# A change to a kernel

A Trainium2 kernel in raw Bass. Each change is traced through the code before it is run; then its result is given, and at the end why.

## The inputs

From the reference program:

~~~python
D_MODEL = 2048
BATCH = 1
SEQ = 256
DEPTH = 1
N_BRANCH = 4
BRANCH_W = 1024
POOL_W = BRANCH_W
POOL_WINDOWS = (2, 4, 8, 16)
POOL_GROUPS = len(POOL_WINDOWS)
POOL_GW = POOL_W // POOL_GROUPS
SGU_W = BRANCH_W
SGU_HEADS = 8
SGU_HD = SGU_W // SGU_HEADS
CHUNK = 128
N_Q_HEADS = 16
N_KV_HEADS = 2
Q_PER_KV = N_Q_HEADS // N_KV_HEADS
HEAD_DIM = 64
ATTN_W = N_Q_HEADS * HEAD_DIM
KV_W = N_KV_HEADS * HEAD_DIM
WINDOW = 128
BLOCK = 128
NUM_BUCKETS = 32
MAX_DISTANCE = 128
CONV_W = BRANCH_W
CONV_K = 31
ALPHA = (2 * DEPTH) ** 0.25
BETA = (8 * DEPTH) ** -0.25
LN_EPS = 1e-5
IN_SPLITS = (POOL_W, POOL_W,
             SGU_W, SGU_W, SGU_W,
             ATTN_W, KV_W, KV_W, ATTN_W,
             2 * CONV_W, CONV_W,
             N_BRANCH * D_MODEL)
D_IN = sum(IN_SPLITS)
SPLIT_POINTS = [int(p) for p in np.cumsum(IN_SPLITS)[:-1]]
GRID_W = 64
CTX_LEN = 256
HEAD_DIM_2 = 128
N_GROUPS = 4
HEADS_PER_GROUP = D_MODEL // (N_GROUPS * HEAD_DIM_2)
Q_BLOCK = 128
def setup_inputs(seed=0):
    out = dict(first_inputs(seed))
    for name, value in second_inputs(seed + 1).items():
        if name != "x":
            out[name + "_2"] = value
    return out
def setup_inputs(seed=0):
    import zlib
    import numpy as np
    out = dict(_drawn_inputs(seed))
    spreads = {}
    factors = {'pool_scale': 6.865,
     'sgu_ln_g': 8.0,
     'sgu_ln_b': 8.0,
     'sgu_b': 5.784,
     'attn_sinks': 8.0,
     'rel_bias': 6.721,
     'conv_b': 8.0,
     'conv_ln_g': 8.0,
     'conv_ln_b': 8.0,
     'g_attn_2': 8.0,
     'g_ffn_2': 4.424,
     'na_rpb_2': 8.0,
     'gqa_gq_2': 8.0,
     'gqa_gk_2': 8.0,
     'mla_gq_2': 8.0,
     'mla_gkv_2': 8.0,
     'diff_lq1_2': 3.697,
     'diff_lk1_2': 3.157,
     'diff_lq2_2': 5.384,
     'diff_lk2_2': 8.0,
     'diff_gsub_2': 8.0,
     'g_final_2': 2.735}
    for name, (base, spread) in spreads.items():
        noise = np.random.default_rng([zlib.crc32(name.encode()), seed]).standard_normal(out[name].shape)
        drawn = base * np.exp(spread * noise) if base else spread * noise
        out[name] = jnp.asarray(drawn.astype(out[name].dtype))
    for name, factor in factors.items():
        out[name] = (out[name] * factor).astype(out[name].dtype)
    return out
~~~

## The kernel

This version passes the check below. Parts that the changes do not touch are left out, as marked.

~~~python
import math
from contextlib import ExitStack
import numpy as np
import concourse.bass as bass
from concourse import mybir
F32 = mybir.dt.float32
F32R = mybir.dt.float32r
ALU = mybir.AluOpType
ACT = mybir.ActivationFunctionType
AX = mybir.AxisListType.X
BASE = 16512
KB = 1024
# ... lines 13 to 21 left out
XT, CT, ALL = (0, 1), (2, 3), (0, 1, 2, 3)
class Marks:
    def __init__(self):
        self.value, self.count, self.seen = {}, {}, set()
    def inc(self, sem, *key, by=1):
        n = self.count.get(id(sem), 0) + by
        self.count[id(sem)] = n
        assert key not in self.seen, key
        self.seen.add(key)
        assert self.value.get(key, (sem, n)) == (sem, n), key
        self.value[key] = (sem, n)
        return sem, by
# ... lines 34 to 43 left out
        self.eng, self.marks, self.dry, self.upto = eng, marks, dry, {}
    def wait_ge(self, *key):
        if self.dry:
            return
        sem, n = self.marks.value[key]
        if self.upto.get(id(sem), 0) < n:
            self.upto[id(sem)] = n
            self.eng.wait_ge(sem, n)
# ... lines 52 to 75 left out
        row, col = (t // 64).astype(np.float32), (t % 64).astype(np.float32)
# ... lines 77 to 84 left out
def flat(ap):
    return ap.rearrange("p a b -> p (a b)")
def f32(ap):
    return ap.bitcast(F32)
class Strip:
    def __init__(self, name, src, kts, ncols, stat, tbs, evac):
        self.name, self.src, self.kts, self.ncols = name, src, kts, ncols
        self.stat, self.tbs, self.evac = stat, tbs, evac
def program(nc, I, out):
    ctx = ExitStack()
    with ctx:
        sems = {}
        def S(name):
            if name not in sems:
                sems[name] = ctx.enter_context(nc.semaphore(name))
            return sems[name]
        def at(name, off, shape, dt=F32):
            assert off % 32 == 0
            return nc.alloc_sbuf_tensor_at(name, shape, dt, offset=BASE + off)
# ... lines 104 to 110 left out
        oFY = o; o += 16 * KB
        oMG = o; o += 16 * KB
        oR1 = o; o += 26 * KB
# ... lines 114 to 123 left out
        sg = at("sg", oSG, [128, 2, 512])
        acc = at("acc", oAC, [128, 2, 512])
        small_at = [oSM]
        def small(name, shape, dt=F32):
            n = 4
            for s in shape[1:]:
                n *= s
            t = at(name, small_at[0], shape, dt)
# ... lines 132 to 138 stand in the diff
        rope_off = small_at[0]
        ropeA = small("ropeA", [128, 2, 2, 128])
# ... lines 141 to 146 left out
        rs = small("rs", [128, 24])
# ... lines 148 to 153 left out
        acx = small("acx", [128, 2, 16])
# ... lines 155 to 158 left out
        scr_x1 = dram("scr_x1", [128, 2, 2048])
# ... lines 160 to 185 left out
        glT = at("glT", oR1 + 8 * KB, [128, 8, 286])
        d_o = at("d_o", oR1, [128, 8, 256])
# ... lines 188 to 200 left out
        x1 = at("x1", oR2, [128, 2, 2048])
        lnr = [at("lnr0", oS1, [128, 2048]), at("lnr1", oSW, [128, 2048])]
        hch = at("hch", oFY, [128, 16, 256], F32R)
# ... lines 204 to 211 stand in the diff
        rt = at("rt", oR1 + 24 * KB, [128, 512])
        pps = [at("pp", oR1 + 20 * KB, [128, 2, 512]), at("ppb", oS1, [128, 2, 512])]
# ... lines 214 to 220 left out
        gq_q = at("gq_q", M1, [128, 2, 4, 128])
# ... lines 222 to 238 left out
        x2 = at("x2", oMG, [128, 2, 2048])
        gta = at("gta", oSW, [128, 2, 512])
        x2p = at("x2p", M0, [128, 2, 2048])
        sqj = at("sqj", oFY + 2 * KB, [128, 2, 512])
        gst = at("gst", oEX, [16, 2, 128])
        fh, fl = at("fh", oFX, [128, 16, 256], F32R), at("fl", oFX + 16 * KB, [128, 16, 256], F32R)
# ... lines 245 to 251 stand in the diff
        gfx = at("gfx", oSG, [128, 2, 512])
        gfy = at("gfy", oFX, [128, 2, 2048])
        col, rows_of, r = {}, [], 0
        for name, src, n in (("c", I["c_2"].rearrange("a (r p) -> (a r) p", p=128), 16),
                             ("cc", I["c_ctx_2"].rearrange("(r p) -> r p", p=128), 16),
                             ("ga", I["g_attn_2"].rearrange("a (r p) -> (a r) p", p=128), 16),
                             ("gf", I["g_ffn_2"].rearrange("a (r p) -> (a r) p", p=128), 16),
                             ("cb", I["conv_b"].rearrange("a (r p) -> (a r) p", p=128), 8),
                             ("sb", I["sgu_b"][0], 8),
# ... lines 261 to 266 left out
        def pcol(name, k=0, n=1):
            return par[:, col[name] + k:col[name] + k + n]
        strips, by_name = [], {}
        def strip(name, src, kts, ncols, stat, tbs, evac, need=(), ktneed=None):
# ... lines 271 to 324 left out
        def win2(name, c0, n, tbs, evac, ktneed=None):
            strip(name, W2[:, c0:c0 + n], range(16), n, st2, tbs, evac, ktneed=ktneed)
        CTN = (("hcT", 1, 7), ("sq1", 1))
        win2("nkc", 512, 512, CT, ("copy", lambda tb: flat(na_k[:, tb, :, :]), CTN), lambda kt, tb: ("hcl", 1, kt // 2))
        win2("nvc", 1024, 512, CT, ("copy", lambda tb: na_v[:, tb, :], ()))
        win2("nq", 0, 512, XT, ("copy", lambda tb: flat(na_q[:, tb, :, :]), (("hxT", 7),)),
# ... lines 331 to 337 stand in the diff
        win2("dfk", 3904, 512, ALL, ("copy", lambda tb: flat(df_k[:, tb, :, :]), (("pv", "gq", 2), ("pv", "gq", 3))))
        win2("dfq", 3392, 512, XT, ("copy", lambda tb: flat(df_q[:, tb, :, :]), ()))
# ... lines 340 to 400 left out
        E = {s.name: s.end for s in strips}
# ... lines 402 to 432 left out
        slots = [(0, 1) if len(rows) == 2 else (p % 2,) for p, (_, rows, _) in enumerate(pieces)]
# ... lines 434 to 445 left out
        B = {}
# ... lines 447 to 456 left out
        B["glT"] = [E["dg1"] + 2 + f // 2 for f in range(8)]
# ... lines 458 to 464 stand in the diff
        B["qk"] = [E["q1"] + 2 + f for f in range(5)]
        B["heads"] = [E["cg1"] + 6 + 10 * g for g in range(4)]
        B["yC"] = [E["bD3"] + 1 + f for f in range(4)]
# ... lines 468 to 474 stand in the diff
        B["gq"] = [E["gkv"] + 10, E["gkv"] + 12, E["gkv"] + 15, E["gkv"] + 17]
# ... lines 476 to 489 left out
        M = Marks()
        bank_of, sum_beat = {}, {}
        def side(*key):
            return banks[bank_of.get(key, 4)]
        def main_ps(s, tb):
            return banks[main_bank[s.name, tb]][:, 0:s.ncols]
        M = Marks()
        bank_of = {}
        def side(*key):
            return banks[bank_of.get(key, 4)]
# ... lines 500 to 527 left out
        def pool(eng, dry):
            W = Waits(eng, M, dry)
            beat = [0]
            def until(b):
                while beat[0] < b:
                    yield
            def power(t, n, *key):
                W.wait_ge("var", *key)
                eng.tensor_tensor(t, t, mhalf[:, 0:n], ALU.pow).then_inc(*M.inc(S("rstd"), "rstd", *key))
# ... lines 537 to 657 left out
            def na_bias():
                for h in range(4):
                    yield from until(B["na"][h] - 4 if h < 2 else B["na"][h - 2] + 2)
                    n = h % 2
                    if h < 2:
                        W.wait_ge("scr_x1")
                        W.wait_ge("hxT", 7)
                        W.wait_ge("scr_na", 1)
                    else:
                        W.wait_ge("biased", h - 2, 1)
                    for r in range(4):
                        src = bass.AP(tensor=scr_na.tensor, offset=(h * 15 + 7 - r) * 128 + 63,
                                      ap=[[60 * 128 - 1, 64], [128, 4], [1, 64]])
                        eng.dma_start(nab[n][(r % 2) * 64:(r % 2) * 64 + 64, r // 2, :, :], src) \
                            .then_inc(*M.inc(S(f"nab_in{n}"), "nab", h, r, by=16))
# ... lines 673 to 691 left out
                        power(sx[:, 10 + x:11 + x], 1, "df", h, x)
            def out2():
                yield from until(E["o0"])
                W.wait_ge("pv", "ml", 3)
                W.wait_ge("scr_x1")
                eng.dma_start(x2[:, :, :], scr_x1).then_inc(*M.inc(S("x2_in"), "x2", by=16))
            def gates():
                for r in range(2):
                    yield from until(B["gT"][r] + 1)
                    W.wait_ge("gst", r)
                    eng.dma_start(scr_gate[r].rearrange("(c p) -> c p", p=128), gst[:, r, :]) \
                        .then_inc(*M.inc(S("gate_out"), "gate", r, by=16))
# ... lines 704 to 739 left out
        def act(eng, dry):
# ... lines 741 to 743 left out
            def until(b):
                while beat[0] < b:
                    yield
            def copy(dst, src):
                return eng.activation(dst, src, ACT.Copy)
# ... lines 749 to 859 left out
            def qk1():
                for k in range(5):
                    yield from until(B["qk"][k] + 1)
                    for i in range(2):
                        f = 2 * k + i
                        W.wait_ge("qkT", f)
                        dst = q_n[:, :, f, :] if f < 8 else kd[:, :, f - 8, :, :].rearrange("p t a b -> p t (a b)")
                        copy(dst, side("qkT", f)[:, 0:256].rearrange("p (t c) -> p t c", t=2)) \
                            .then_inc(*M.inc(S("qk1"), "qk", f))
            def heads1(g):
# ... lines 870 to 874 left out
                for bq in range(2):
                    for hh in range(4):
                        p = pb[:, hh, 0:128] if bq == 0 else pb[:, hh, 128:384]
                        n = 4 * bq + hh
                        eng.activation(p, p, ACT.Exp, bias=sx[:, 1, n:n + 1], scale=1.0,
                                       accum_out=sx[:, 2, n:n + 1]).then_inc(*M.inc(S("exp1"), "exp1", g, bq, hh))
# ... lines 881 to 887 stand in the diff
                            W.wait_ge("pv1", 0, g)
                        elif g >= 2:
                            W.wait_ge("pv1", 1, g - 2)
                        elif u == 0:
                            W.wait_ge("yT", "D", 3)
# ... lines 893 to 909 stand in the diff
                    W.wait_ge("ctn", tb)
                    if tb:
# ... lines 912 to 919 stand in the diff
                for tb in range(2):
                    yield from until(B["x1"] + 3 + 2 * tb)
                    W.wait_ge("x1", tb)
                    W.wait_ge(*(("sq1", 0) if tb else ("csq", 1)))
# ... lines 924 to 930 stand in the diff
                    n, r = len(src), src[0].shape[1]
                    W.wait_ge("T", key, i)
                    copy(dst, side("T", key, i)[0:r, 0:n * 128].rearrange("p (t c) -> p t c", t=n)) \
                        .then_inc(*M.inc(S("heads_T"), "Tc", key, i))
            def attend(c, h, b, scale, dst, bias=False):
# ... lines 936 to 939 left out
                for x in range(2):
                    src = pp[:, x, :] if bias else side("lg", c, h, x)[:, :]
# ... lines 942 to 1014 left out
            def ot_high():
                for h in range(8):
                    yield from until(B["ot"][h])
                    W.wait_ge("acc", "dfv", 3)
# ... lines 1019 to 1032 stand in the diff
                    W.wait_ge("rstd", "rms3", tb)
# ... lines 1034 to 1036 left out
            def hidden():
                for s in range(11):
                    for c in range(2):
                        yield from until(E[f"fu{s}"] + 2 + c)
                        W.wait_ge("idT", s, c)
                        if s >= 6:
                            W.wait_ge("acc", "wd03", 1)
# ... lines 1044 to 1092 left out
        def dve(eng, dry):
# ... lines 1094 to 1097 left out
            def until(b):
                while beat[0] < b:
                    yield
# ... lines 1101 to 1129 left out
            def ada_end(p):
                yield from until(sum_beat[p] + 1)
# ... lines 1132 to 1140 stand in the diff
                def ev(ins, step="ev"):
# ... lines 1142 to 1311 left out
            def sgu():
                for k in range(4):
                    tb, hp = k // 2, k % 2
# ... lines 1315 to 1322 left out
            def conv():
# ... lines 1324 to 1326 left out
                eng.memset(glT[:, :, 0:30], 0.0).then_inc(*M.inc(S("conv_zero"), "conv_zero"))
# ... lines 1328 to 1330 left out
                W.wait_ge("glT", 7)
                W.wait_ge("cw")
                for k in range(31):
                    for f in range(8):
# ... lines 1335 to 1350 stand in the diff
                    y = d_y[:, tb, s * 512:(s + 1) * 512]
# ... lines 1352 to 1355 left out
                    W.wait_ge("ev", f"ds{s}", tb)
                    tt(y, y, d_g[:, tb, s * 512:(s + 1) * 512], ALU.mult).then_inc(*M.inc(S("conv_out_dve"), "y_d", k))
            def heads1(g):
# ... lines 1359 to 1388 left out
                ts(sx[:, 1, :], sx[:, 0, :], -1.0, None, ALU.mult).then_inc(*M.inc(S("soft1"), "neg1", g))
# ... lines 1390 to 1392 left out
                W.wait_ge("exp1", g)
# ... lines 1394 to 1400 stand in the diff
                    ob = side("pv1", g)[:, 256 * bq:256 * bq + 256].rearrange("p (h d) -> p h d", h=4)
                    ri = sx[:, 4, 4 * bq:4 * bq + 4].unsqueeze(2).broadcast_to([128, 4, 64])
                    od = pb[:, bq, 0:256].rearrange("p (h d) -> p h d", h=4)
                    tt(od, ob, ri, ALU.mult).then_inc(*M.inc(S("soft1"), "od1", g, bq))
                for bq in range(2):
                    cg = c_g[:, bq, 256 * g:256 * g + 256]
                    W.wait_ge("od1", g, bq)
# ... lines 1408 to 1440 stand in the diff
                    W.wait_ge("mod", row, 3)
                W.wait_ge("exb_free", 4)
                for x in range(2):
                    stt(acx[:, x, :], mod[:, 1 + 2 * x, :], 1.0, pcol("ga", 0, 16), ALU.add, ALU.mult) \
                        .then_inc(*M.inc(S("acx"), "acx", x))
                for tb in range(2):
# ... lines 1447 to 1466 stand in the diff
                    W.wait_ge("stz", 3, tb)
                    eng.bn_aggr(mvz[:, tb, :], flat(stz[:, tb, :, :])).then_inc(*M.inc(S("ln_dve"), "mvz", tb))
# ... lines 1469 to 1472 left out
                for tb in range(2):
                    W.wait_ge("rstd", "ln1", tb)
                    for c in range(2):
# ... lines 1476 to 1478 left out
                        stt(x, x, mvz[:, tb, 0:1], lnr[0][:, cs], ALU.subtract, ALU.mult) \
                            .then_inc(*M.inc(S("x1"), "x1a", tb, c))
                        W.wait_ge("x1a", tb, c)
                        stt(x, x, rs[:, 2 + tb:3 + tb], lnr[1][:, cs], ALU.mult, ALU.add) \
                            .then_inc(*M.inc(S("x1"), "x1c", tb, c))
                    M.value["x1", tb] = M.value["x1c", tb, 1]
                yield from until(B["x1"] + 6)
# ... lines 1486 to 1498 stand in the diff
                s1 = cs[:, 1, 0:hd].unsqueeze(1).broadcast_to([128, g, hd])
# ... lines 1500 to 1681 left out
            def norm2():
                e = E["o3"]
                def power_in(tb):
                    W.wait_ge("sq2", 3, tb)
                    eng.tensor_reduce(rs[:, 16 + tb:17 + tb], smx[:, 0, 0, 4 * tb:4 * tb + 4], AX, ALU.add) \
# ... lines 1687 to 1706 stand in the diff
                    tt(fl[:, 4 * q:4 * q + 4, cs], sg[:, q % 2, :].rearrange("p (k c) -> p k c", k=4),
                       f32(fh[:, 4 * q:4 * q + 4, cs]), ALU.subtract).then_inc(*M.inc(S("hT_dve"), "h2l", tb, q))
# ... lines 1709 to 1711 left out
                for n in range(4):
# ... lines 1713 to 1726 stand in the diff
                            power_in(1)
            def hidden():
                for s in range(11):
                    for c in range(2):
# ... lines 1731 to 1733 left out
                        tt(flat(idl[:, kt:kt + 2, :]), side("idT", s, c)[:, :], f32(flat(idh[:, kt:kt + 2, :])),
                           ALU.subtract).then_inc(*M.inc(S("hidden_lo"), "idl", s, c))
            def final():
                for tb in XT:
# ... lines 1738 to 1743 left out
                    W.wait_ge("rstd", "rms3", tb)
                    W.wait_ge("gx", 2, tb)
                    r = rs[:, 22 + tb:23 + tb]
                    ts(gfy[:, tb, 1024:1536], gfy[:, tb, 1024:1536], r, None, ALU.mult) \
# ... lines 1748 to 1754 stand in the diff
                lo(kp)
# ... lines 1756 to 1788 left out
        def pe(eng, dry):
# ... lines 1790 to 1792 left out
            def until(b):
                while beat[0] < b:
                    yield
            def take(key, freed, last, hold=0):
                b = min(busy, key=lambda b: (busy[b], b))
                assert busy[b] <= beat[0], (key, beat[0], busy)
                busy[b] = max(last, hold)
                if b in owner:
                    W.wait_ge(*owner[b])
                owner[b] = freed
                bank_of[key] = b
                return banks[b]
            def mm(dst, l, r, start=True, stop=True):
                return eng.matmul(dst, l, r, start=start, stop=stop)
            def tr(dst, src):
                n = src.shape[0]
                return eng.transpose(dst, src, ident[0:n, 0:n])
# ... lines 1810 to 1915 left out
            def sgu():
                for j in range(4):
                    tb, hp = j // 2, j % 2
# ... lines 1919 to 1926 left out
            def conv():
                for f in range(8):
                    yield from until(B["glT"][f])
                    ps = take(("glT", f), ("glc", f), B["glT"][f] + 1)
                    W.wait_ge("ev", "dg1", 1)
                    for tb in range(2):
                        ins = tr(ps[:, tb * 128:(tb + 1) * 128], d_n[:, tb, f * 128:(f + 1) * 128])
                    ins.then_inc(*M.inc(S("side"), "glT", f))
                for j in range(4):
# ... lines 1936 to 1942 stand in the diff
            def qk1():
# ... lines 1944 to 1952 left out
            def heads1(g):
                u, b = g % 2, B["heads"][g]
                pb, pt = pbs[u], pts[u]
                for hp in range(2):
                    yield from until(b + hp)
                    for i in range(2):
# ... lines 1959 to 1964 left out
                        mm(ps[:, 128:384], q_n[off:off + 64, 1, fb, :],
# ... lines 1966 to 1982 stand in the diff
                        vk = slice(kv * 64, kv * 64 + 64)
                        o1, o2 = bo[:, hh * 64:hh * 64 + 64], bo[:, 256 + hh * 64:256 + hh * 64 + 64]
                        W.wait_ge("pt1", g, hp, i)
                        mm(o1, pt[:, i, 0:128], vv[:, 0, vk])
# ... lines 1987 to 1993 stand in the diff
                    ps = take((key + "T", *kp_key, kp), (freed, *kp_key, kp), b[kp] + 1)
                    for e in ready:
                        W.wait_ge(*e)
# ... lines 1997 to 2015 stand in the diff
                    yield from until(b + i // 2)
# ... lines 2017 to 2021 left out
                    ins.then_inc(*M.inc(S("side"), "T", key, i))
# ... lines 2023 to 2066 left out
            def diff(h):
# ... lines 2068 to 2084 left out
                bo = take(("dfo", h), ("dfc", h), b + 6)
# ... lines 2086 to 2098 left out
            def gates():
                for r in range(2):
                    row = 6 + r
                    yield from until(B["gT"][r])
                    ps = take(("gT", r), ("gst", r), B["gT"][r] + 1)
                    for n in range(4):
                        W.wait_ge("mod", row, n)
# ... lines 2106 to 2120 stand in the diff
                    for c in range(2):
                        yield from until(E[f"fu{s}"] + 1 + c)
                        ps = take(("idT", s, c), ("idl", s, c), E[f"fu{s}"] + 2 + c)
                        W.wait_ge("ev", f"fu{s}", 1)
# ... lines 2125 to 2130 left out
            chains = [small_start(), mixer(), rows_T(("yT", "A"), B["yA"], a_in, ("yl", "A"), ("grp", 3)), sgu(),
# ... lines 2132 to 2141 stand in the diff
                      *[attend("na", h, B["na"][h], lambda x, h=h: [(na_q[:, x, h, :], na_k[:, :, h, :])],
# ... lines 2143 to 2216 left out
~~~

## The check

Each version is built for the chip and then run in the instruction-level simulator with its race detector on. The run must end, and the outputs must be finite and agree with the reference within bounds. A version can fail by a data race, a semaphore race, a deadlock, NaN or inf, wrong values, a read of memory that it has not written, or a refusal by the build. The simulator fills memory that was never written with NaN and refuses most reads of bytes that still belong to an earlier tile.

## Change 1, to the kernel above

~~~diff
--- before.py
+++ after.py
@@ -132,7 +132,6 @@
             small_at[0] += -(-n // 32) * 32
             return t
         ident = small("ident", [128, 128])
-        ones = small("ones", [128, 128])
         par = small("par", [128, 112])
         mod = small("mod", [128, 8, 16])
         brow = small("brow", [128, 512])
@@ -204,8 +203,7 @@
         hcl = at("hcl", oFY + 16 * KB, [128, 16, 256], F32R)
         ctn = at("ctn", oR1, [128, 2048])
         sqt = at("sqt", oR1 + 8 * KB, [128, 2048])
-        dgc = at("dgc", oR1 + 16 * KB, [128, 128])
-        dgx = at("dgx", oR1, [128, 2, 128])
+        x1s = at("x1s", oMG, [128, 2, 2048])
         hxh, hxl = mh, ml
         ot = at("ot", oSW, [128, 8, 256])
         nab = [at(f"nab{i}", oR2 + (12 + 2 * i) * KB, [128, 2, 4, 64]) for i in range(2)]
@@ -245,7 +243,6 @@
         sil = at("sil", oFY, [128, 2, 512])
         hn = at("hn", oFY + 4 * KB, [128, 2, 512])
         gtf = at("gtf", oFY + 8 * KB, [128, 4, 512])
-        dgf = at("dgf", oFY, [128, 2, 128])
         idh = at("idh", oR1, [128, 24, 256], F32R)
         idl = at("idl", oR1 + 24 * KB, [128, 24, 256], F32R)
         gfin = at("gfin", oS1, [128, 2048])
@@ -331,7 +328,7 @@
              lambda kt, tb: ("hxl", kt // 2))
         win2("nk", 512, 512, XT, ("copy", lambda tb: flat(na_k[:, tb, :, :]), ()))
         win2("nv", 1024, 512, XT, ("copy", lambda tb: na_v[:, tb, :], ()))
-        win2("gq", 1536, 512, XT, ("copy", lambda tb: flat(gq_q[:, tb, :, :]), (("scr_x1",),)))
+        win2("gq", 1536, 512, XT, ("copy", lambda tb: flat(gq_q[:, tb, :, :]), (("scr_x1",), ("x1s", 1))))
         win2("gkv", 2048, 512, ALL, ("copy", lambda tb: flat(gq_kv[:, tb, :, :]), ()))
         win2("mlq", 2560, 512, XT, ("copy", lambda tb: ml_q[:, tb, :], (("pv", "na", 2), ("pv", "na", 3))))
         win2("mlc", 3072, 320, ALL, ("copy", lambda tb: ml_c[:, tb, :], ()))
@@ -458,7 +455,7 @@
         B["taps"] = E["dg1"] + 7
         TAPS = 2.25
         B["cb"] = B["taps"] + int(248 / TAPS) + 1
-        B["dy"] = [B["cb"] + 6 + f for f in range(4)]
+        B["dy"] = [B["cb"] + 4 + f for f in range(4)]
         B["ln_d"] = B["dy"][3] + 2
         B["swish"] = [B["ln_d"] + 10 + f for f in range(4)]
         B["yD"] = [B["swish"][3] + 4 + f for f in range(4)]
@@ -468,7 +465,7 @@
         B["mT"] = [E["gC3"] + 1 + f // 2 for f in range(6)] + [E["bC3"] + 2, E["bC3"] + 3]
         B["hc"] = [E["bC3"] + 6, E["bC3"] + 18]
         B["x1"] = E["wo3"] + 1
-        B["hx"] = [E["wo3"] + 10 + k for k in range(8)]
+        B["hx"] = [E["wo3"] + 11 + k for k in range(8)]
         B["naT"] = E["nq"] + 4, E["nk"] + 3
         B["na"] = [E["nv"] + 3 + 3 * h for h in range(4)]
         B["gqT"] = E["gq"] + 5, E["gkv"] + 8
@@ -881,7 +878,7 @@
                 W.wait_ge("sink1", g)
                 eng.activation(sx[:, 3, :], sx[:, 3, :], ACT.Exp).then_inc(*M.inc(S("exp1"), "exp1", g))
                 for hp in range(2):
-                    yield from until(b + 5 + hp)
+                    yield from until(b + 6 + hp)
                     for i in range(2):
                         W.wait_ge("pT1", g, hp, i)
                         if hp:
@@ -893,17 +890,29 @@
                         else:
                             W.wait_ge("sgu", 3)
                         copy(pt[:, i, :], side("pT1", g, hp, i)[:, 0:384]).then_inc(*M.inc(S("pT1"), "pt1", g, hp, i))
-            def hT_high(key, b, hi_, w, *free):
+            def affine(dst, src, key, kt, Ac, Bc):
+                n = src.shape[1] // 4 if key[0] == "h2t" else src.shape[1] // 2
+                for k in range(src.shape[1] // n):
+                    ins = eng.activation(dst[:, k * n:(k + 1) * n], src[:, k * n:(k + 1) * n], ACT.Identity,
+                                         bias=Bc[:, kt + k:kt + k + 1], scale=Ac[:, kt + k:kt + k + 1])
+                ins.then_inc(*M.inc(S("hT_aff"), *key))
+            def hT_high(key, b, Ac, Bc, hi_, w, *free):
+                c0, n = w[1], w[2]
                 for kp in range(8):
                     yield from until(b[kp] + 1)
                     if kp == 0:
                         for k in free:
                             W.wait_ge(*k)
-                    g = kp % 2
+                    else:
+                        W.wait_ge(key + "h", *w[0], kp - 1)
+                    if kp >= 2:
+                        W.wait_ge(key + "l", *w[0], kp - 2)
+                    g = sg[:, kp % 2, 0:2 * n]
+                    W.wait_ge(key + "T", *w[0], kp)
+                    affine(g, side(key + "T", *w[0], kp)[:, 0:2 * n], (key + "t", *w[0], kp), 2 * kp, Ac, Bc)
                     W.wait_ge(key + "t", *w[0], kp)
-                    c0, n = w[1], w[2]
-                    copy(hi_[:, 2 * kp:2 * kp + 2, c0:c0 + n],
-                         sg[:, g, 0:2 * n].rearrange("p (k c) -> p k c", k=2)).then_inc(*M.inc(S("hT_hi"), key + "h", *w[0], kp))
+                    copy(hi_[:, 2 * kp:2 * kp + 2, c0:c0 + n], g.rearrange("p (k c) -> p k c", k=2)) \
+                        .then_inc(*M.inc(S("hT_hi"), key + "h", *w[0], kp))
             def context():
                 for tb in range(2):
                     yield from until(B["hc"][tb])
@@ -912,8 +921,14 @@
                         W.wait_ge("var", "hc", 0)
                     eng.activation(sqt[:, :], ctn[:, :], ACT.Square, accum_out=rs[:, 1:2]) \
                         .then_inc(*M.inc(S("squares"), "csq", tb))
-                    yield from hT_high("hc", [B["hc"][tb] + 4 + k for k in range(8)], hch, ((tb,), tb * 128, 128),
-                                       ("mT", 7), ("acc", "bC3", 1))
+                    yield from until(B["hc"][tb] + 2)
+                    W.wait_ge("rstd", "hc", tb)
+                    W.wait_ge("csq", tb)
+                    eng.activation(ctn[:, :], ctn[:, :], ACT.Copy, scale=rs[:, 2:3]).then_inc(*M.inc(S("scaled"), "ctns", tb))
+                    yield from hT_high("hc", [B["hc"][tb] + 4 + k for k in range(8)], acx[:, 1, :], mod[:, 2, :], hch,
+                                       ((tb,), tb * 128, 128), ("mT", 7), ("acc", "bC3", 1), ("acx", 1),
+                                       ("ev", "bC3", 0), ("ev", "bC3", 1),
+                                       *((("hcl", 0, 6), ("hcl", 0, 7)) if tb else ()))
             def norm1():
                 yield from until(B["x1"])
                 yield from until(B["x1"] + 2)
@@ -924,7 +939,14 @@
                     eng.activation(sqt[:, :], x1[:, tb, :], ACT.Square, accum_out=rs[:, 4 + tb:5 + tb]) \
                         .then_inc(*M.inc(S("squares"), "sq1", tb))
                 eng.dma_start(scr_x1, x1[:, :, :]).then_inc(*M.inc(S("scr_x1"), "scr_x1", by=16))
-                yield from hT_high("hx", B["hx"], hxh, ((), 0, 256), ("acc", "wo3", 1))
+                for tb in range(2):
+                    yield from until(B["x1"] + 7 + tb)
+                    W.wait_ge("rstd", "rms1", tb)
+                    W.wait_ge("mT", 7)
+                    eng.activation(x1s[:, tb, :], x1[:, tb, :], ACT.Copy, scale=rs[:, 6 + tb:7 + tb]) \
+                        .then_inc(*M.inc(S("scaled"), "x1s", tb))
+                yield from hT_high("hx", B["hx"], acx[:, 0, :], mod[:, 0, :], hxh, ((), 0, 256), ("acc", "wo3", 1),
+                                   ("acx", 0), ("hcl", 1, 6), ("hcl", 1, 7))
             def in_place(key, b, blocks):
                 for i, (src, dst) in enumerate(blocks):
                     yield from until(b + 1 + i // 2)
@@ -1019,14 +1041,39 @@
                     W.wait_ge("o", "na" if h < 4 else "gq", h % 4)
                     copy(oh[:, h, :], ot[:, h, :]).then_inc(*M.inc(S("oT_hi"), "oTh", h))
             def norm2():
-                for tb in XT:
-                    for q in range(4):
-                        yield from until(B["h2"][tb] + 1 + q // 2)
-                        W.wait_ge("acc", "o3", 1)
-                        W.wait_ge("h2t", tb, q)
-                        copy(fh[:, 4 * q:4 * q + 4, tb * 128:(tb + 1) * 128],
-                             sg[:, q % 2, :].rearrange("p (k c) -> p k c", k=4)) \
-                            .then_inc(*M.inc(S("hT_hi"), "h2h", tb, q))
+                e = E["o3"]
+                def scale(tb):
+                    W.wait_ge("rstd", "rms2", tb)
+                    W.wait_ge("ev0", "o3", tb)
+                    for n in range(4):
+                        ks = slice(n * 512, n * 512 + 512)
+                        eng.activation(x2p[:, tb, ks], x2[:, tb, ks], ACT.Copy, scale=rs[:, 18 + tb:19 + tb]) \
+                            .then_inc(*M.inc(S("scaled"), "x2s", tb, n))
+                def quarter(tb, q):
+                    g = sg[:, q % 2, :]
+                    W.wait_ge("acf")
+                    W.wait_ge("ev", "o3", tb)
+                    if (tb, q) >= (0, 2):
+                        W.wait_ge("h2l", *divmod(4 * tb + q - 2, 4))
+                    W.wait_ge("h2T", tb, q)
+                    affine(g, side("h2T", tb, q)[:, :], ("h2t", tb, q), 4 * q, acx[:, 0, :], mod[:, 4, :])
+                    W.wait_ge("acc", "o3", 1)
+                    W.wait_ge("h2t", tb, q)
+                    copy(fh[:, 4 * q:4 * q + 4, tb * 128:(tb + 1) * 128], g.rearrange("p (k c) -> p k c", k=4)) \
+                        .then_inc(*M.inc(S("hT_hi"), "h2h", tb, q))
+                yield from until(e)
+                scale(0)
+                quarter(0, 0)
+                quarter(0, 1)
+                yield from until(e + 1)
+                quarter(0, 2)
+                quarter(0, 3)
+                yield from until(e + 2)
+                scale(1)
+                for h in range(2):
+                    yield from until(e + 3 + h)
+                    quarter(1, 2 * h)
+                    quarter(1, 2 * h + 1)
             def final():
                 for tb in XT:
                     yield from until(closed["wd13", tb] + 1)
@@ -1132,9 +1179,10 @@
                 _, rows, n = pieces[p]
                 W.wait_ge("ada_sum", p)
                 for m, row in enumerate(rows):
-                    eng.tensor_copy(mod[:, row, 4 * n:4 * n + 4], side("ada_sum", p)[:, 4 * m:4 * m + 4]) \
+                    eng.tensor_reduce(mod[:, row, 4 * n:4 * n + 4],
+                                      side("ada_sum", p, m)[:, :].rearrange("p (q t) -> p q t", q=4), AX, ALU.add) \
                         .then_inc(*M.inc(S("mod"), "mod", row, n))
-                M.value["mods", p] = M.value["mod", rows[-1], n]
+                    M.value["mods", p, m] = M.value["mod", row, n]
             def evacuate(s, tb):
                 kind, n, ps = s.evac[0], s.ncols, main_ps(s, tb)
                 g = sg[:, tb % 2, 0:n]
@@ -1335,16 +1383,12 @@
                         yield from until(B["taps"] + int((8 * k + f) / TAPS))
                         w, d = cw[:, f, k:k + 1], d_o[:, f, :]
                         if k == 0:
-                            ins = ts(d, glT[:, f, k:k + 256], w, None, ALU.mult)
+                            ins = ts(d, glT[:, f, k:k + 256], w, pcol("cb", f), ALU.mult, ALU.add)
                         else:
                             W.wait_ge("tap", k - 1, f)
                             ins = stt(d, glT[:, f, k:k + 256], w, d, ALU.mult, ALU.add)
                         ins.then_inc(*M.inc(S("conv_taps"), "tap", k, f))
                 M.value["taps",] = M.value["tap", 30, 7]
-                yield from until(B["cb"])
-                for f in range(8):
-                    W.wait_ge("tap", 30, f)
-                    ts(d_o[:, f, :], d_o[:, f, :], pcol("cb", f), None, ALU.add).then_inc(*M.inc(S("conv_taps"), "cb", f))
                 for k in range(4):
                     yield from until(B["swish"][k] + 1)
                     tb, s = k // 2, k % 2
@@ -1394,7 +1438,7 @@
                 tt(sx[:, 2, :], sx[:, 2, :], sx[:, 3, :], ALU.add).then_inc(*M.inc(S("soft1"), "sum1", g))
                 W.wait_ge("sum1", g)
                 eng.reciprocal(sx[:, 4, :], sx[:, 2, :]).then_inc(*M.inc(S("soft1"), "rec1", g))
-                yield from until(b + 7)
+                yield from until(b + 9)
                 W.wait_ge("rec1", g)
                 W.wait_ge("pv1", 1, g)
                 for bq in range(2):
@@ -1408,33 +1452,16 @@
                     W.wait_ge("ev", "cg1", 1)
                     ins = tt(cg, cg, pb[:, bq, 0:256], ALU.mult)
                 ins.then_inc(*M.inc(S("soft1"), "out1", g))
-            def hT(key, b, Ac, Bc, hi_, lo_, w, *free):
-                for kp in range(9):
-                    if kp < 8:
-                        yield from until(b[kp] + 1)
-                        if kp == 0:
-                            for e in free:
-                                W.wait_ge(*e)
-                        if kp >= 2:
-                            W.wait_ge(key + "l", *w[0], kp - 2)
-                        W.wait_ge(key + "T", *w[0], kp)
-                        n = w[2]
-                        for k in range(2):
-                            kt = 2 * kp + k
-                            ins = ts(sg[:, kp % 2, k * n:(k + 1) * n], side(key + "T", *w[0], kp)[:, k * n:(k + 1) * n],
-                                     Ac[:, kt:kt + 1], Bc[:, kt:kt + 1], ALU.mult, ALU.add)
-                        ins.then_inc(*M.inc(S("hT_dve"), key + "t", *w[0], kp))
-                    if kp:
-                        q = kp - 1
-                        W.wait_ge(key + "h", *w[0], q)
-                        c0, n = w[1], w[2]
-                        tt(lo_[:, 2 * q:2 * q + 2, c0:c0 + n], sg[:, q % 2, 0:2 * n].rearrange("p (k c) -> p k c", k=2),
-                           f32(hi_[:, 2 * q:2 * q + 2, c0:c0 + n]), ALU.subtract) \
-                            .then_inc(*M.inc(S("hT_dve"), key + "l", *w[0], q))
+            def hT_low(key, b, hi_, lo_, w):
+                c0, n = w[1], w[2]
+                for kp in range(8):
+                    yield from until(b[kp] + 2)
+                    W.wait_ge(key + "h", *w[0], kp)
+                    tt(lo_[:, 2 * kp:2 * kp + 2, c0:c0 + n], sg[:, kp % 2, 0:2 * n].rearrange("p (k c) -> p k c", k=2),
+                       f32(hi_[:, 2 * kp:2 * kp + 2, c0:c0 + n]), ALU.subtract) \
+                        .then_inc(*M.inc(S("hT_dve"), key + "l", *w[0], kp))
             def variance(src, n, div, eps, dst, *key):
                 ts(dst, src, 1.0 / div, eps, ALU.mult, ALU.add).then_inc(*M.inc(S("var"), "var", *key))
-            def diagonal(dst, r, *key):
-                ts(dst, ident[:, :], r, None, ALU.mult).then_inc(*M.inc(S("diag"), "diag", *key))
             def context():
                 yield from until(B["hc"][0])
                 for row in range(4):
@@ -1447,20 +1474,9 @@
                     yield from until(B["hc"][tb])
                     W.wait_ge("csq", tb)
                     if tb:
-                        W.wait_ge("diag", "hc", 0)
+                        W.wait_ge("ctns", 0)
                     variance(rs[:, 1:2], 1, 2048, EPS_RMS, rs[:, 2:3], "hc", tb)
-                    yield from until(B["hc"][tb] + 1)
-                    W.wait_ge("rstd", "hc", tb)
-                    if tb:
-                        W.wait_ge("hcT", 0, 7)
-                    else:
-                        W.wait_ge("out1", 3)
-                        W.wait_ge("pT1", 3, 1, 1)
-                        W.wait_ge("pT1", 2, 1, 1)
-                    diagonal(dgc[:, :], rs[:, 2:3], "hc", tb)
-                    yield from hT("hc", [B["hc"][tb] + 4 + k for k in range(8)], acx[:, 1, :], mod[:, 2, :], hch, hcl,
-                                  ((tb,), tb * 128, 128), ("acx", 1), ("ev", "bC3", 0), ("ev", "bC3", 1),
-                                  *((("hcl", 0, 7),) if tb else ()))
+                    yield from hT_low("hc", [B["hc"][tb] + 4 + k for k in range(8)], hch, hcl, ((tb,), tb * 128, 128))
             def norm1():
                 yield from until(B["x1"])
                 for tb in range(2):
@@ -1486,13 +1502,7 @@
                 for tb in range(2):
                     W.wait_ge("sq1", tb)
                     variance(rs[:, 4 + tb:5 + tb], 1, 2048, EPS_RMS, rs[:, 6 + tb:7 + tb], "rms1", tb)
-                yield from until(B["x1"] + 7)
-                W.wait_ge("hcT", 1, 7)
-                for tb in range(2):
-                    W.wait_ge("rstd", "rms1", tb)
-                    diagonal(dgx[:, tb, :], rs[:, 6 + tb:7 + tb], "rms1", tb)
-                yield from hT("hx", B["hx"], acx[:, 0, :], mod[:, 0, :], hxh, hxl,
-                              ((), 0, 256), ("hcl", 1, 7), ("hcl", 1, 6))
+                yield from hT_low("hx", B["hx"], hxh, hxl, ((), 0, 256))
             def rope(x, cs, d, key, *ready):
                 g, hd = x.shape[1], d // 2
                 tmp = rt[:, 0:g * d].rearrange("p (g d) -> p g d", g=g)
@@ -1687,20 +1697,6 @@
                         .then_inc(*M.inc(S("norm_dve"), "sum2", tb))
                     W.wait_ge("sum2", tb)
                     variance(rs[:, 16 + tb:17 + tb], 1, 2048, EPS_RMS, rs[:, 18 + tb:19 + tb], "rms2", tb)
-                def diag(tb):
-                    W.wait_ge("rstd", "rms2", tb)
-                    diagonal(dgf[:, tb, :], rs[:, 18 + tb:19 + tb], "rms2", tb)
-                def quarter(tb, q):
-                    W.wait_ge("acf")
-                    W.wait_ge("ev", "o3", 1)
-                    if (tb, q) >= (0, 2):
-                        W.wait_ge("h2l", *divmod(4 * tb + q - 2, 4))
-                    W.wait_ge("h2T", tb, q)
-                    for k in range(4):
-                        kt, ks = 4 * q + k, slice(k * 128, (k + 1) * 128)
-                        ins = ts(sg[:, q % 2, ks], side("h2T", tb, q)[:, ks], acx[:, 0, kt:kt + 1], mod[:, 4, kt:kt + 1],
-                                 ALU.mult, ALU.add)
-                    ins.then_inc(*M.inc(S("hT_dve"), "h2t", tb, q))
                 def low_quarter(tb, q):
                     cs = slice(tb * 128, (tb + 1) * 128)
                     W.wait_ge("h2h", tb, q)
@@ -1713,14 +1709,9 @@
                     W.wait_ge("mod", 4, n)
                     W.wait_ge("mod", 5, n)
                 stt(acx[:, 0, :], mod[:, 5, :], 1.0, pcol("gf", 0, 16), ALU.add, ALU.mult).then_inc(*M.inc(S("acx"), "acf"))
-                diag(0)
                 for tb in XT:
                     for h in range(2):
                         yield from until(B["h2"][tb] + 1 + h)
-                        if (tb, h) == (0, 1):
-                            diag(1)
-                        quarter(tb, 2 * h)
-                        quarter(tb, 2 * h + 1)
                         low_quarter(tb, 2 * h)
                         low_quarter(tb, 2 * h + 1)
                         if (tb, h) == (0, 0):
@@ -1748,7 +1739,6 @@
                         .then_inc(*M.inc(S("result"), "scaled3", tb))
                     stt(gfy[:, tb, 1536:2048], x2[:, tb, 1536:2048], r, gfin[:, 1536:2048], ALU.mult, ALU.mult) \
                         .then_inc(*M.inc(S("result"), "result", tb, 1))
-            eng.memset(ones[:, :], 1.0).then_inc(*M.inc(S("ones"), "ones"))
             eng.memset(mhalf[:, :], -0.5).then_inc(*M.inc(S("ones"), "half"))
             for kp in range(4):
                 xT(kp)
@@ -1936,7 +1926,7 @@
                     tb, fp = j // 2, j % 2
                     yield from until(B["dy"][j])
                     ps = take(("dyT", j), ("dyc", j), B["dy"][j] + 1)
-                    W.wait_ge("cb", 7)
+                    W.wait_ge("taps")
                     for f in range(4):
                         ins = tr(ps[:, f * 128:(f + 1) * 128], d_o[:, 4 * fp + f, tb * 128:(tb + 1) * 128])
                     ins.then_inc(*M.inc(S("side"), "dyT", j))
@@ -1966,17 +1956,17 @@
                            kd[off:off + 64, :, kv, :, :].rearrange("p t a b -> p t (a b)")) \
                             .then_inc(*M.inc(S("side"), "lg1", g, hp, i))
                 for hp in range(2):
-                    yield from until(b + 4 + hp)
+                    yield from until(b + 5 + hp)
                     W.wait_ge("exp1", g)
                     for i in range(2):
-                        ps = take(("pT1", g, hp, i), ("pt1", g, hp, i), b + 5 + hp)
+                        ps = take(("pT1", g, hp, i), ("pt1", g, hp, i), b + 6 + 2 * hp)
                         for c in range(3):
                             ins = tr(ps[:, c * 128:(c + 1) * 128], pb[:, 2 * hp + i, c * 128:(c + 1) * 128])
                         ins.then_inc(*M.inc(S("side"), "pT1", g, hp, i))
                 for hp in range(2):
-                    yield from until(b + 5 + hp)
+                    yield from until(b + 7 + hp)
                     if hp == 0:
-                        bo = take(("pv1", g), ("od1", g, 1), b + 7)
+                        bo = take(("pv1", g), ("od1", g, 1), b + 9)
                     for i in range(2):
                         hh = 2 * hp + i
                         kv = (4 * g + hh) // 8
@@ -1987,7 +1977,7 @@
                         mm(o2, pt[:, i, 128:256], vv[:, 0, vk], True, False)
                         ins = mm(o2, pt[:, i, 256:384], vv[:, 1, vk], False, True)
                     ins.then_inc(*M.inc(S("side"), "pv1", hp, g))
-            def scaled_T(key, b, kp_key, freed, src, dg, tbs, *ready):
+            def scaled_T(key, b, kp_key, freed, src, tbs, *ready):
                 nb = len(tbs)
                 for kp in range(8):
                     yield from until(b[kp])
@@ -1997,19 +1987,17 @@
                     for k in range(2):
                         for x, tb in enumerate(tbs):
                             kt = 2 * kp + k
-                            ins = mm(ps[:, (nb * k + x) * 128:(nb * k + x + 1) * 128], src(tb)[:, kt * 128:(kt + 1) * 128],
-                                     dg(tb))
+                            ins = tr(ps[:, (nb * k + x) * 128:(nb * k + x + 1) * 128], src(tb)[:, kt * 128:(kt + 1) * 128])
                     ins.then_inc(*M.inc(S("side"), key + "T", *kp_key, kp))
             def h2_T():
                 for tb in XT:
                     yield from until(B["h2"][tb])
                     for q in range(4):
                         ps = take(("h2T", tb, q), ("h2t", tb, q), B["h2"][tb] + 1 + q // 2)
-                        W.wait_ge("diag", "rms2", tb)
-                        W.wait_ge("ev", "o3", tb)
+                        W.wait_ge("x2s", tb, q)
                         for k in range(4):
                             kt = 4 * q + k
-                            ins = mm(ps[:, k * 128:(k + 1) * 128], x2[:, tb, kt * 128:(kt + 1) * 128], dgf[:, tb, :])
+                            ins = tr(ps[:, k * 128:(k + 1) * 128], x2p[:, tb, kt * 128:(kt + 1) * 128])
                         ins.then_inc(*M.inc(S("side"), "h2T", tb, q))
             def in_place(key, b, blocks, *ready):
                 for i, src in enumerate(blocks):
@@ -2106,15 +2094,15 @@
                     tr(ps[0:16, 0:128], mod[:, row, :]).then_inc(*M.inc(S("side"), "gT", r))
             def ada_sum(p):
                 yield from until(ada_beat[p] + 4)
-                while min(busy.values()) > beat[0]:
+                two = len(slots[p])
+                while sorted(busy.values())[two - 1] > beat[0]:
                     yield
-                two = len(slots[p])
                 sum_beat[p] = beat[0]
-                ps = take(("ada_sum", p), ("mods", p), beat[0] + 1)
                 W.wait_ge("ada", p, 15, two - 1)
                 for m in range(two):
+                    ps = take(("ada_sum", p, m), ("mods", p, m), beat[0] + 1)
                     for q in range(4):
-                        ins = mm(ps[:, 4 * m + q:4 * m + q + 1], acc[:, slots[p][m], q * 128:(q + 1) * 128], ones[:, 0:1])
+                        ins = tr(ps[:, q * 128:(q + 1) * 128], acc[:, slots[p][m], q * 128:(q + 1) * 128])
                 ins.then_inc(*M.inc(S("side"), "ada_sum", p))
             def hidden():
                 for s in range(11):
@@ -2132,10 +2120,9 @@
                       rows_T(("yT", "B"), B["yB"], u_n, ("yl", "B"), ("sgu_out", 3)), conv(),
                       rows_T(("yT", "D"), B["yD"], d_y, ("yl", "D"), ("y_d", 3)), qk1(), *[heads1(g) for g in range(4)],
                       rows_T(("yT", "C"), B["yC"], c_g, ("yl", "C"), ("out1", 3), ("out1", 2)), merged_T(),
-                      *[scaled_T("hc", [B["hc"][tb] + 4 + k for k in range(8)], (tb,), "hct", lambda t: ctn,
-                                 lambda t: dgc[:, :], (0,), ("diag", "hc", tb), ("ctn", tb)) for tb in range(2)],
-                      scaled_T("hx", B["hx"], (), "hxt", lambda tb: x1[:, tb, :],
-                               lambda tb: dgx[:, tb, :], XT, ("diag", "rms1", 1), ("x1", 1)),
+                      *[scaled_T("hc", [B["hc"][tb] + 4 + k for k in range(8)], (tb,), "hct", lambda t: ctn, (0,),
+                                 ("ctns", tb)) for tb in range(2)],
+                      scaled_T("hx", B["hx"], (), "hxt", lambda tb: x1s[:, tb, :], XT, ("x1s", 1)),
                       in_place("naq", B["naT"][0], [[na_q[:, tb, h, :] for tb in XT] for h in range(4)], ("ea", "nq", 1)),
                       in_place("nak", B["naT"][1], [[na_k[:, tb, h, :] for tb in ALL] for h in range(4)],
                                ("ea", "nk", 1), ("ea", "nkc", 3)),
~~~

### Trace

1. The diff in order.
- `ones` goes, so later `small` offsets move down 512 bytes.
- `dgc`, `dgx` and `dgf` go. `x1s` [128,2,2048] fp32 appears at `oMG`.
- The `gq` evacuation also waits `("x1s", 1)`.
- `B["dy"]` is 2 earlier and `B["hx"]` 1 later.
- `heads1`: the `pT1` copies, transposes, `pv1` and `od1` move later.
- The affine of `hT` moves from DVE to ACT (`affine`, `hT_high`). DVE keeps `hT_low`.
- ACT scales `ctn` in place and writes `x1s` and `x2p`. PE uses plain transposes instead of products with diagonals.
- `ada_sum` becomes transposes into one or two banks plus `tensor_reduce`.
- The conv bias folds into tap 0, and `dyT` waits `taps`.

2. `ada_sum` arithmetic. Bank m holds at [p, q*128+t] the value `acc[t, slot, q*128+p]`. The reduce over t of [128,4,128] gives [128,4], the four columns `4*n:4*n+4` of `mod`, which equals the old column sums. Each bank gets 512 fp32 = 2 KiB, one bank. The DVE reduce has one PSUM input and an SBUF output, both legal.

3. `ada_sum` banks. With `two` = 2, the loop yields until the second smallest `busy` is at most the beat, so both `take` calls satisfy the assert. Each owner `("mods", p, m)` gets a value inside the `m` loop. `ada_sum` is incremented only on the last transpose. MATMULs complete in program order by the Trainium skill on TensorE, so that mark covers bank 0 too. Whether another chain takes a bank later in the same beat depends on left-out chain order.

4. Conv. Tap 0 is `ts(d, glT.., w, pcol("cb", f), mult, add)`: two [P,1] scalars. `par` is fp32; the dtype of `cw` is on a left-out line. The bias is added once, before the accumulating taps, so the sum is equal up to rounding. `M.value["taps",]` is tap 30 of f = 7, the last increment. The last tap is due at `taps` + int(247/2.25) = +109. `B["cb"]` is +111 and `dy[0]` is +115, so the producer is issued before the waiting beat.

5. `heads1`. Could the later beats form a cycle?
- PE transposes hp = 0 at b+5 and hp = 1 at b+6. ACT copies at b+6 and b+7.
- The hp = 1 copy waits `pv1 0 g`, which PE issues at b+7 after `pt1 g 0`. PE issues hp = 1's `pv1` at b+8, and DVE scales at b+9.
- The hp = 1 transpose banks stay busy to b+8, after the PE instruction that their copies need.
- Heads are 10 beats apart, so the next head starts at b+10. No cycle shows here.

6. Context scaling. ACT squares `ctn` (`csq`), waits `rstd hc tb` and `csq tb`, and writes `ctn` in place with `ctns`. PE waits `("ctns", tb)`. DVE overwrites `rs[:, 2:3]` for tb = 1 only after `ctns 0`, its last reader. The removed waits `out1 3` and `pT1 ..` guarded `dgc`, which no longer exists. The `ctn` reload for tb = 1 is left out.

7. `hT_high` on `sg`. For kp = 0 and 1 of tb = 1 the slots are free by `hcl 0 6` and `hcl 0 7`; for kp >= 2 by the mark kp-2. `acx 1` follows the DVE waits on rows 0 to 3 of `mod`, so `mod[:, 2, :]` is covered. The affine reads PSUM and writes SBUF on ACT, and `hct` is waited on before the copy. This closes.

8. The new buffer `x1s`. Which bytes does it occupy, and who else holds them? The layout reads `oFY = o; o += 16 * KB` and then `oMG = o; o += 16 * KB`, so `oMG = oFY + 16 KB`. `x1s` takes 2*2048*4 = 16384 bytes per partition: `oFY+16 KB` to `oFY+32 KB`. The context line reads `hcl = at("hcl", oFY + 16 * KB, [128, 16, 256], F32R)`: 16*256*4 = 16384 bytes at the same start. The two buffers coincide byte for byte.

9. Is `hcl` dead when `x1s` is written? DVE writes it in `hT_low("hc", ...)`. Its readers include these strips over the context blocks:
- `nkc` has tbs `CT` and needs `("hcl", 1, kt // 2)` per kt.
- `nvc` has tbs `CT`.
- `gkv`, `mlc` and `dfk` have tbs `ALL`, which includes blocks 2 and 3.

The stationary selector `st2` is left out, but the printed `hcl` need of `nkc` shows its use there. These strips are declared after the `wo` work, and `B["hx"]` at `E["wo3"] + 11` precedes the x strips that wait `hxl`. So `hcl` is live across the writing of `x1s`.

10. What holds the write back? The writer is
`W.wait_ge("rstd", "rms1", tb)`, `W.wait_ge("mT", 7)`, then `eng.activation(x1s[:, tb, :], x1[:, tb, :], ACT.Copy, ...)`, at `B["x1"] + 7 + tb` = `E["wo3"] + 8` and +9. `mT 7` frees the merged data that earlier sat in `oMG`. `rstd rms1` traces back through DVE and the `wo3` evacuation. Neither names a completion of `nkc` or `nvc`, and neither can name `gkv`, `mlc` or `dfk`, which come later.

11. Trips. At tb = 0, ACT writes the first 8 KiB, which is `hcl[:, 0:8, :]`, kts 0 to 7. At tb = 1 it writes kts 8 to 15. PE streams context products from those kts with only forward waits on `hcl` marks. Could `("hcl", 1, 7)` close this? It is waited by ACT in the free list of the `hx` pass, after `x1s`, and it marks a DVE write, not a PE read. The hazard therefore stays open: an ACT write against PE reads, with no semaphore ordering. The Trainium skill's overview calls unsynced concurrent access to the same memory a real hazard.

12. Consequence beyond the ordering. Even with an accidental order for `nkc`, `gkv` and the later `ALL` strips would use scaled x1 as the low part of the context. These are finite values of order one in place of small residues, so results would also be wrong. The old code had no such clash, since `dgx` sat in `oR1`.

13. `x1` and `oR2`. `gq` now waits `x1s 1` beside `scr_x1`, and `nab` loads wait `hxT 7`, which follows `x1s 1` on PE. These readers are covered. `x2` also sits at `oMG`, but its load waits `pv ml 3`, after `hxT` on PE.

14. `norm2`. The sg guard weakens from `("ev", "o3", 1)` to `("ev", "o3", tb)`. `quarter(0, 1)` writes `sg[:, 1, :]`, and `evacuate` uses `sg[:, tb % 2, ...]`. Whether the `o3` evacuation of tb = 1 uses it is left out, so this is open. `quarter(0, 2)` needs `h2l 0 0`, which DVE issues before `power_in(1)`, so that pair makes no cycle.

15. Weighing. The `x1s`/`hcl` overlap rests on printed addresses and sizes, and no printed wait orders it. The clash comes before `norm2` and before any output comparison. With the race detector on, the forecast is a data race between ACT's `x1s` write and PE's reads of `hcl`. Wrong values are the second reading.

Verdict before the run: it fails with a data race (chance of passing: 6 in 100).

### Result

The version read memory that it had not written, or went out of bounds.

~~~text
RuntimeError: Attempt to read data for sbuf tensor hcl_119 (id: 76) accessed memory that's potentially conflicting with
  - x1s_122 (line 103, 
~~~

## Trying a fix

Steps 8 to 11 already found this fault: the refusal names `hcl_119` as read and `x1s_122` as the conflicting tile, the two 16 KB tiles at `oMG`. The message is cut after `line 103`. The scaled rows need storage disjoint from `hcl`; `x1`, already saved by `scr_x1`, supplies it.

~~~diff
--- before.py
+++ after.py
@@ -204,5 +204,4 @@
         ctn = at("ctn", oR1, [128, 2048])
         sqt = at("sqt", oR1 + 8 * KB, [128, 2048])
-        x1s = at("x1s", oMG, [128, 2, 2048])
         hxh, hxl = mh, ml
         ot = at("ot", oSW, [128, 8, 256])
@@ -943,6 +942,7 @@
                     yield from until(B["x1"] + 7 + tb)
                     W.wait_ge("rstd", "rms1", tb)
-                    W.wait_ge("mT", 7)
-                    eng.activation(x1s[:, tb, :], x1[:, tb, :], ACT.Copy, scale=rs[:, 6 + tb:7 + tb]) \
+                    W.wait_ge("sq1", tb)
+                    W.wait_ge("scr_x1")
+                    eng.activation(x1[:, tb, :], x1[:, tb, :], ACT.Copy, scale=rs[:, 6 + tb:7 + tb]) \
                         .then_inc(*M.inc(S("scaled"), "x1s", tb))
                 yield from hT_high("hx", B["hx"], acx[:, 0, :], mod[:, 0, :], hxh, ((), 0, 256), ("acc", "wo3", 1),
@@ -2123,5 +2123,5 @@
                       *[scaled_T("hc", [B["hc"][tb] + 4 + k for k in range(8)], (tb,), "hct", lambda t: ctn, (0,),
                                  ("ctns", tb)) for tb in range(2)],
-                      scaled_T("hx", B["hx"], (), "hxt", lambda tb: x1s[:, tb, :], XT, ("x1s", 1)),
+                      scaled_T("hx", B["hx"], (), "hxt", lambda tb: x1[:, tb, :], XT, ("x1s", 1)),
                       in_place("naq", B["naT"][0], [[na_q[:, tb, h, :] for tb in XT] for h in range(4)], ("ea", "nq", 1)),
                       in_place("nak", B["naT"][1], [[na_k[:, tb, h, :] for tb in ALL] for h in range(4)],
~~~

The write to `oMG` disappears. `sq1` and the completed `scr_x1` DMA precede the in-place scaling, and the transposes wait for `x1s 1`; `x2` later reloads the unscaled copy. The added DMA wait names work issued earlier by the same generator, so it forms no visible cycle. The main risk is a second fault that the first one hid, above all in `norm2`, where `sg` and `x2p` are guarded by left-out evacuation lines. Chance of passing: 66 in 100.

The patched version failed with a data race.

~~~text
RaceCondition: Single-core race (core 0)
WRITE(sg_52) without proper synchronization with prior op READ(sg_52) which is DVE instruction #1892, but this WRITE is only synchronized with DVE instructions through #1887.
Prior Instruction I-9808 : DVE TensorTensor wait:S[evac_dve]>=111 out=[dt.float32@x2_151_set+3584:[[4096, 128], [1, 512]]] in=[dt.float32@x2_151_set+3584:[[4096, 128], [1, 512]], dt.float32@sg_52_set+512:[[1024, 128], [1, 512]]] op=AluOpType.add  update:S[evac_dve]++1
Current Instruction I-4911 : ACT Activation wait:S[side]>=296 out=[dt.float32@sg_52_set+512:[[1024, 128], [1, 128]]] in=[dt.float32@pb5_set:[[512, 128], [1, 128]], dt.float32@mod_56_set+68:[[128, 128], [1, 1]], dt.float32@acx_72_set+4:[[32, 128], [1, 1]], 0] func=ActivationFunctionType.Identity 
~~~

### A second try, on top of the first

The first fault is gone: the run no longer refuses `hcl`, and a race that it hid now shows. The current WRITE is ACT's Identity into `sg` at element 512, with scale at `acx` element 4 and bias at `mod` element 68 = 4*16+4: `quarter(0, 1)` in `norm2`. The prior READ is DVE #1892, which adds `sg[:, 1, :]` into `x2` at 3584 = 2048+1536, the `o3` evacuation of block 1. ACT is ordered only through DVE #1887. Change 1 moved this affine off DVE and made its guard `("ev", "o3", tb)`, which for tb = 0 covers only the other half of `sg`; step 14 left this open. The guard has to follow the half written, so `quarter(0, 1)` must wait for block 1. `quarter(0, 3)` has the same slip in its direct guard, though its `h2l 0 1` wait comes later.

~~~diff
--- before.py
+++ after.py
@@ -1053,5 +1053,5 @@
                     g = sg[:, q % 2, :]
                     W.wait_ge("acf")
-                    W.wait_ge("ev", "o3", tb)
+                    W.wait_ge("ev", "o3", max(tb, q % 2))
                     if (tb, q) >= (0, 2):
                         W.wait_ge("h2l", *divmod(4 * tb + q - 2, 4))
~~~

The affine into `sg[:, 1, :]` now starts after DVE's last read of that half, while `quarter(0, 0)` keeps its early start. The risk is a cycle through the left-out evacuation, but the product in `sg` appears to be DVE's own, and the old code placed that evacuation before the quarters. PE's transposes need only `x2s`, issued earlier by `scale(0)`. A later hidden fault remains possible. Chance of passing: 77 in 100.

The patched version passed the check.

The run confirms that scaling `x1` in place and guarding by the half of `sg` written pass together; the first was also run alone, where the refusal over `hcl` was gone, but the second was not run without the first, and the patched version was not run on a chip. Both cure their faults. The patch gives up the separate `x1s` buffer, the scaling's overlap with the saving DMA, and the overlap of `quarter(0, 1)` with block 1's evacuation. "PE's transposes need only `x2s`" is false: `take` also has `W.wait_ge(*owner[b])`. That DVE makes the product in `sg` was a guess at left-out lines.

## Why change 1 failed

The rule that decides the first case is the checker's: it refuses most reads of bytes now held by another tensor. The overlap itself comes from the code. The reader is likely a PE product of a context strip. Before the change nothing was placed on those bytes for this pass: the diagonals `dgx` stood in `oR1`, away from the context's low parts.

The second rule is the race detector's: a write needs an order after the last read of the same bytes, and a mark for block 0 says nothing of block 1's read. Before the change DVE itself wrote these quarters and waited `("ev", "o3", 1)` before every one.

A chip would be harmed by the first fault (not run): those reads would take scaled `x1` for the context's low parts.

The trace in hindsight. Steps 8 to 11 reached the cause of the first failure; step 15 chose the wrong class. It assumed that the race detector would speak first. Step 12 had already said that later `ALL` strips read `hcl` after the overwrite, and the stated check refuses most reads of bytes that belong to another tile. A certain wrong-owner read should have ranked above a possible race.

Step 14 rightly left `quarter(0, 1)` open, since the kind of the `o3` evacuation is not printed. The run of the first try settled it: that evacuation does read the half of `sg` that its `g = sg[:, tb % 2, 0:n]` gives block 1. The weakened guard was thus a second fault of the change, hidden by the first. The patched version waits by the half that is written.

To carry over. When a change adds a tensor at a fixed address, compute its byte range against every tensor there and list the last read of each. If a later read through the old name is certain, this simulator may report the wrong owner rather than a race. When a change narrows a wait, match the mark to the buffer half that is written, not to the block that is being worked on.
